# Start-up reorder: memory projection first, vector and gate loads moved to the GpSimd queue, first Strassen products interleaved with normalisation and gates

A Trainium2 kernel in Tile, reviewed for correctness before it was run.

## The reference

~~~python
import jax, jax.numpy as jnp
from jax import lax
import numpy as np
D_MODEL = 1024
BATCH = 1
SEQ = 1024
DEPTH = 1
DEC_BATCH = 8
DEC_SEQ = 1
PAST_LEN = 8192
PAGE_SIZE = 128
GLA_HEADS = 4
GLA_DK = D_MODEL // 2 // GLA_HEADS
GLA_DV = D_MODEL // GLA_HEADS
GLA_KEY_WIDTH = GLA_HEADS * GLA_DK
GLA_VAL_WIDTH = GLA_HEADS * GLA_DV
GATE_RANK = 16
GATE_TAU = 16.0
CHUNK = 64
POOL_WINDOWS = (2, 4, 8, 16)
POOL_GROUPS = 4
POOL_WIDTH = D_MODEL
POOL_GROUP_DIM = POOL_WIDTH // POOL_GROUPS
POOL_HIST = max(POOL_WINDOWS) - 1
N_MEM = 256
XA_HEADS = 4
XA_HEAD_DIM = D_MODEL // XA_HEADS
XA_WIDTH = XA_HEADS * XA_HEAD_DIM
N_BRANCH = 3
BRANCH_WIDTH = D_MODEL
EPS = 1e-6
SPLITS = (GLA_KEY_WIDTH, GLA_KEY_WIDTH, GLA_VAL_WIDTH, GLA_VAL_WIDTH, GATE_RANK,
          POOL_WIDTH, POOL_WIDTH, XA_WIDTH, XA_WIDTH, N_BRANCH * D_MODEL)
N_IN = sum(SPLITS)
kernel_name = 'gla_pool_xattn_hybrid_step'
def rmsnorm(x, g):
    xf = x.astype(jnp.float32)
    y = xf * lax.rsqrt(jnp.mean(xf * xf, axis=-1, keepdims=True) + EPS)
    return (y * g.astype(jnp.float32)).astype(x.dtype)
def gla_chunked(q, k, v, log_a, S0):
    B, T, H, _ = q.shape
    C = CHUNK if T % CHUNK == 0 else T
    N = T // C
    def blk(z):
        return z.astype(jnp.float32).reshape(B, N, C, H, -1).transpose(0, 3, 1, 2, 4)
    qb, kb, vb, ab = blk(q), blk(k), blk(v), blk(log_a)
    b = jnp.cumsum(ab, axis=3)
    b_last = b[:, :, :, -1:]
    q_dec = qb * jnp.exp(b)
    k_inv = kb * jnp.exp(-b)
    k_end = kb * jnp.exp(b_last - b)
    mask = np.tril(np.ones((C, C), dtype=bool))
    att = jnp.where(mask, jnp.einsum('bhncd,bhnsd->bhncs', q_dec, k_inv), 0.0)
    o_intra = jnp.einsum('bhncs,bhnse->bhnce', att, vb)
    dS = jnp.einsum('bhncd,bhnce->bhnde', k_end, vb)
    decay = jnp.exp(b_last[:, :, :, 0])
    def step(S, inp):
        dS_n, dec_n = inp
        return dec_n[..., None] * S + dS_n, S
    S_final, S_before = lax.scan(step, S0.astype(jnp.float32),
                                 (dS.transpose(2, 0, 1, 3, 4), decay.transpose(2, 0, 1, 3)))
    S_before = S_before.transpose(1, 2, 0, 3, 4)
    o_inter = jnp.einsum('bhncd,bhnde->bhnce', q_dec, S_before)
    o = (o_inter + o_intra).transpose(0, 2, 3, 1, 4).reshape(B, T, H, -1)
    return o, S_final
def multiscale_pool(u, hist, pos0, pool_w, pool_scale):
    B, T, W = u.shape
    n_hist = hist.shape[1]
    ext = jnp.concatenate([hist.astype(u.dtype), u], axis=1).astype(jnp.float32)
    cs = jnp.concatenate([jnp.zeros((B, 1, W), jnp.float32), jnp.cumsum(ext, axis=1)], axis=1)
    ends = np.arange(n_hist + 1, n_hist + T + 1)
    pos = pos0 + np.arange(T)
    groups = []
    for g, w in enumerate(POOL_WINDOWS):
        sl = slice(g * POOL_GROUP_DIM, (g + 1) * POOL_GROUP_DIM)
        starts = np.maximum(ends - w, 0)
        count = np.minimum(w, pos + 1).astype(np.float32)
        s = cs[:, ends, sl] - cs[:, starts, sl]
        groups.append(s / count[None, :, None])
    mean = jnp.stack(groups, axis=2)
    diff = mean - u.astype(jnp.float32).reshape(B, T, POOL_GROUPS, POOL_GROUP_DIM)
    mixed = jnp.einsum('btgc,gce->btge', diff, pool_w.astype(jnp.float32)).reshape(B, T, W)
    mixed = mixed * pool_scale.astype(jnp.float32)
    new_hist = ext[:, -POOL_HIST:].astype(u.dtype)
    return mixed.astype(u.dtype), new_hist
def cross_attn(q, mk, mv):
    s = jnp.einsum('bthd,bmhd->bhtm', q.astype(jnp.float32), mk.astype(jnp.float32)) * (XA_HEAD_DIM ** -0.5)
    p = jax.nn.softmax(s, axis=-1)
    o = jnp.einsum('bhtm,bmhd->bthd', p, mv.astype(jnp.float32))
    return o.astype(q.dtype)
def mixer_layer(x, mem_k, mem_v, S0, pool_hist, pos0,
                w_in, w_a2, b_a, gla_gain, pool_w, pool_scale, w_branch, w_out, norm_gain):
    B, T, _ = x.shape
    h = rmsnorm(x, norm_gain)
    proj = h @ w_in
    split_pts = [int(p) for p in np.cumsum(SPLITS)[:-1]]
    q, k, v, gla_g, a_lr, u, pool_g, xq, xg, merge = jnp.split(proj, split_pts, axis=-1)
    q = q.reshape(B, T, GLA_HEADS, GLA_DK) * (GLA_DK ** -0.5)
    k = k.reshape(B, T, GLA_HEADS, GLA_DK)
    v = v.reshape(B, T, GLA_HEADS, GLA_DV)
    z = (a_lr @ w_a2 + b_a).astype(jnp.float32)
    log_a = (jax.nn.log_sigmoid(z) / GATE_TAU).reshape(B, T, GLA_HEADS, GLA_DK)
    o, S = gla_chunked(q, k, v, log_a, S0)
    o = rmsnorm(o, gla_gain.reshape(GLA_HEADS, GLA_DV)).reshape(B, T, GLA_VAL_WIDTH).astype(x.dtype)
    br_gla = o * jax.nn.silu(gla_g)
    p, new_hist = multiscale_pool(u, pool_hist, pos0, pool_w, pool_scale)
    br_pool = p * jax.nn.silu(pool_g)
    c = cross_attn(xq.reshape(B, T, XA_HEADS, XA_HEAD_DIM), mem_k, mem_v).reshape(B, T, XA_WIDTH)
    br_x = c * jax.nn.silu(xg)
    branches = jnp.stack([br_gla, br_pool, br_x], axis=2)
    bproj = jnp.einsum('btnw,nwd->btnd', branches, w_branch)
    gates = jax.nn.sigmoid(merge.astype(jnp.float32)).reshape(B, T, N_BRANCH, D_MODEL)
    merged = jnp.sum(gates * bproj.astype(jnp.float32), axis=2).astype(x.dtype)
    y = merged @ w_out
    return x + y, S.astype(x.dtype), new_hist
def setup_inputs(seed: int = 0) -> dict:
    key = jax.random.key(seed)
    ks = jax.random.split(key, 24)
    f32 = jnp.float32
    nrm = lambda kk, shape, scale: jax.random.normal(kk, shape, f32) * scale
    return {
        'x_prompt': nrm(ks[0], (BATCH, SEQ, D_MODEL), 1.0),
        'x_sample': nrm(ks[1], (DEC_BATCH, DEC_SEQ, D_MODEL), 1.0),
        'mem_prompt': nrm(ks[2], (BATCH, N_MEM, D_MODEL), 1.0),
        'cache_mem_k': nrm(ks[3], (DEPTH, DEC_BATCH, N_MEM, XA_HEADS, XA_HEAD_DIM), 1.0),
        'cache_mem_v': nrm(ks[4], (DEPTH, DEC_BATCH, N_MEM, XA_HEADS, XA_HEAD_DIM), 1.0),
        'state_gla': nrm(ks[5], (DEPTH, DEC_BATCH, GLA_HEADS, GLA_DK, GLA_DV), 1.0),
        'state_pool': nrm(ks[6], (DEPTH, DEC_BATCH, POOL_HIST, POOL_WIDTH), 1.0),
        'w_in': nrm(ks[7], (DEPTH, D_MODEL, N_IN), D_MODEL ** -0.5),
        'w_a2': nrm(ks[8], (DEPTH, GATE_RANK, GLA_KEY_WIDTH), GATE_RANK ** -0.5),
        'b_a': nrm(ks[9], (DEPTH, GLA_KEY_WIDTH), 0.1),
        'gla_gain': 1.0 + nrm(ks[10], (DEPTH, GLA_VAL_WIDTH), 0.1),
        'pool_w': nrm(ks[11], (DEPTH, POOL_GROUPS, POOL_GROUP_DIM, POOL_GROUP_DIM), POOL_GROUP_DIM ** -0.5),
        'pool_scale': 1.0 + nrm(ks[12], (DEPTH, POOL_WIDTH), 0.1),
        'w_mk': nrm(ks[13], (DEPTH, D_MODEL, XA_WIDTH), D_MODEL ** -0.5),
        'w_mv': nrm(ks[14], (DEPTH, D_MODEL, XA_WIDTH), D_MODEL ** -0.5),
        'w_branch': nrm(ks[15], (DEPTH, N_BRANCH, BRANCH_WIDTH, D_MODEL), BRANCH_WIDTH ** -0.5),
        'w_out': nrm(ks[16], (DEPTH, D_MODEL, D_MODEL), D_MODEL ** -0.5),
        'norm_gain': 1.0 + nrm(ks[17], (DEPTH, D_MODEL), 0.1),
        'final_gain': 1.0 + nrm(ks[18], (D_MODEL,), 0.1),
    }
def reference(x_prompt, x_sample, mem_prompt, cache_mem_k, cache_mem_v, state_gla, state_pool,
              w_in, w_a2, b_a, gla_gain, pool_w, pool_scale, w_mk, w_mv, w_branch, w_out,
              norm_gain, final_gain):
    xp, xs = x_prompt, x_sample
    Bp, Mp = mem_prompt.shape[0], mem_prompt.shape[1]
    mk_list, mv_list, glap_list, poolp_list, glas_list, pools_list = [], [], [], [], [], []
    for l in range(DEPTH):
        params = (w_in[l], w_a2[l], b_a[l], gla_gain[l], pool_w[l], pool_scale[l], w_branch[l], w_out[l], norm_gain[l])
        mk = (mem_prompt @ w_mk[l]).reshape(Bp, Mp, XA_HEADS, XA_HEAD_DIM)
        mv = (mem_prompt @ w_mv[l]).reshape(Bp, Mp, XA_HEADS, XA_HEAD_DIM)
        S0p = jnp.zeros((xp.shape[0], GLA_HEADS, GLA_DK, GLA_DV), jnp.float32)
        hist0 = jnp.zeros((xp.shape[0], 0, POOL_WIDTH), xp.dtype)
        xp, Sp, hp = mixer_layer(xp, mk, mv, S0p, hist0, 0, *params)
        xs, Ss, hs = mixer_layer(xs, cache_mem_k[l], cache_mem_v[l], state_gla[l].astype(jnp.float32),
                                 state_pool[l], PAST_LEN, *params)
        mk_list.append(mk)
        mv_list.append(mv)
        glap_list.append(Sp)
        poolp_list.append(hp)
        glas_list.append(Ss)
        pools_list.append(hs)
    y_prompt = rmsnorm(xp, final_gain)
    y_sample = rmsnorm(xs, final_gain)
    return (y_prompt, y_sample, jnp.stack(mk_list), jnp.stack(mv_list), jnp.stack(glap_list),
            jnp.stack(poolp_list), jnp.stack(glas_list), jnp.stack(pools_list))
_drawn_inputs = setup_inputs
def setup_inputs(seed=0):
    import zlib
    import numpy as np
    out = dict(_drawn_inputs(seed))
    spreads = {}
    factors = {}
    for name, (base, spread) in spreads.items():
        noise = np.random.default_rng([zlib.crc32(name.encode()), seed]).standard_normal(out[name].shape)
        drawn = base * np.exp(spread * noise) if base else spread * noise
        out[name] = __import__('jax').numpy.asarray(drawn.astype(out[name].dtype))
    for name, factor in factors.items():
        out[name] = (out[name] * factor).astype(out[name].dtype)
    return out
~~~

## The kernel before

This version passed the check below.

Parts that the change does not touch are left out, as marked.

~~~python
import math
from contextlib import ExitStack
import concourse.bass as bass
import concourse.tile as tile
from concourse import mybir
from concourse.masks import make_identity
from concourse._compat import with_exitstack
F32 = mybir.dt.float32
F32R = mybir.dt.float32r
I32 = mybir.dt.int32
U8 = mybir.dt.uint8
BF16 = mybir.dt.bfloat16
AF = mybir.ActivationFunctionType
ALU = mybir.AluOpType
AX = mybir.AxisListType
P = 128
D = 1024
T = 1024
NS = 8
TT = T + NS
NK = D // P
NH = 4
DK = 128
DV = 256
NM = 256
EPS = 1e-6
TAU = 16.0
CH = ((0, 384), (384, 384), (768, 264))
HT = TT // 2
QT = HT // 2
CT = 256
GATE = 16
NE = 30
NR = 14
WORK_A, WORK_B = 493.0, 108.0
WINDOWS = (2, 4, 8, 16)
HIST = 15
O_Q, O_K, O_V, O_G, O_A, O_U, O_PG, O_XQ, O_XG, O_M = (
    0, 512, 1024, 2048, 3072, 3088, 4112, 5136, 6160, 7184)
EW = 1032
EXP_LN_SET = 6
@with_exitstack
def trunk_kernel(ctx: ExitStack, tc: tile.TileContext,
                 x_p, x_s, mem, ck, cv, st_gla, st_pool, w_in, w_a2, b_a, gla_gain,
                 pool_w, pool_scale, w_mk, w_mv, w_branch, w_out, norm_gain, final_gain,
                 y_p, y_s, o_mk, o_mv, o_gla_p, o_pool_p, o_gla_s, o_pool_s):
    nc = tc.nc
    x_p, x_s, mem = x_p[0], x_s[:, 0, :], mem[0]
    ck, cv, st_gla, st_pool = ck[0], cv[0], st_gla[0], st_pool[0]
    w_in, w_a2, b_a, gla_gain = w_in[0], w_a2[0], b_a[0], gla_gain[0]
    pool_w, pool_scale, w_mk, w_mv = pool_w[0], pool_scale[0], w_mk[0], w_mv[0]
    w_branch, w_out, norm_gain = w_branch[0], w_out[0], norm_gain[0]
    y_p, y_s = y_p[0], y_s[:, 0, :]
    o_mk, o_mv = (o[0, 0].rearrange("m h d -> m (h d)") for o in (o_mk, o_mv))
    o_gla_p, o_pool_p, o_gla_s, o_pool_s = o_gla_p[0, 0], o_pool_p[0, 0], o_gla_s[0], o_pool_s[0]
    nosync = mybir.DependencyInfo(mybir.DependencyClass.NoSync, mybir.DependencyReason.DATA)
    table = {"load": None, "others": [], "exps": [], "new": []}
    def exp_ln_table():
        load = nc.scalar.add_instruction(mybir.InstLoadActFuncSet(
            act_func_set_id=EXP_LN_SET, name=nc.get_next_instruction_name(), engine=nc.scalar.engine,
            ins=[], outs=[]))
        for i in table["others"]:
            tc.add_manual_dep(load.ins, i.ins.name, nosync, reason="table set")
        table["load"], table["others"] = load, []
    def act(out, x, func, **kw):
        i = nc.scalar.activation(out, x, func, **kw)
        if func in (AF.Sigmoid, AF.Silu):
            table["others"].append(i)
            for e in table["exps"]:
                tc.add_manual_dep(i.ins, e.ins.name, nosync, reason="table set")
        else:
            tc.add_manual_dep(i.ins, table["load"].ins.name, nosync, reason="table set")
            table["new"].append(i)
        return i
    def other_table():
        table["exps"], table["new"] = table["new"], []
    exp_ln_table()
    cp = ctx.enter_context(tc.tile_pool(name="cp", bufs=1))
    dr = ctx.enter_context(tc.tile_pool(name="dr", bufs=1, space=bass.MemoryType.DRAM))
    ep = ctx.enter_context(tc.tile_pool(name="ep", bufs=NE))
    wk = ctx.enter_context(tc.tile_pool(name="wk", bufs=1))
    ps = ctx.enter_context(tc.tile_pool(name="ps", bufs=1, space=bass.MemoryType.PSUM))
    ctx.enter_context(tc.manual_schedule(engines={nc.tensor.engine, nc.sync.engine}))
    def PX():
        return ps.tile([P, 512], F32, tag="px", name="px", bufs=6)
    def PZ():
        return ps.tile([P, 512], F32, tag="pz", name="pz", bufs=2)
    def shaped(t, shape):
        n = math.prod(shape)
        t = t[:, :n]
        if len(shape) == 2:
            t = t.rearrange("p (a b) -> p a b", a=shape[0])
        elif len(shape) == 3:
            t = t.rearrange("p (a b c) -> p a b c", a=shape[0], b=shape[1])
        return t
    def E(shape, dt=F32, name="e"):
        return shaped(ep.tile([P, EW], dt, tag="e", name=name), shape)
    def R(shape, dt=F32, name="r"):
        return shaped(wk.tile([P, 512], dt, tag="ring", name=name, bufs=NR), shape)
    def V(shape, dt=F32, name="v"):
        return shaped(wk.tile([P, 512], dt, tag="own", name=name, bufs=4), shape)
    def RAW(name):
        return wk.tile([P, 4, CT], F32, tag="raw", name=name, bufs=3)
    def W2(name, dt=F32R):
        return wk.tile([P, 4, P], dt, tag="w2", name=name, bufs=8)
    def Q(name):
        return wk.tile([P, QT], F32, tag="q", name=name, bufs=5)
    def tiny(w, name="t", bufs=8):
        return wk.tile([P, 16], F32, tag="t", name=name, bufs=bufs)[:, :w]
    ident = cp.tile([P, P], F32, name="ident")
    make_identity(nc, ident)
    nmask = cp.tile([P, P], U8, name="nmask")
    mkf = R([P], name="mkf")
    nc.gpsimd.memset(mkf, 1.0)
    nc.gpsimd.affine_select(out=mkf, in_=mkf, compare_op=ALU.is_ge, fill=0.0,
                            base=-1, pattern=[[-1, P]], channel_multiplier=1)
    nc.vector.tensor_copy(nmask, mkf)
    zeros = cp.tile([P, P], F32, name="zeros")
    nc.gpsimd.memset(zeros, 0.0)
    smask = cp.tile([P, CT], BF16, name="smask")
    nc.gpsimd.memset(smask, 1.0)
    nc.gpsimd.memset(smask.rearrange("p (c t) -> p c t", t=64)[:, :, 0:1], 0.0)
    epst = cp.tile([P, 4], F32, name="epst")
    nc.gpsimd.memset(epst[:, 1:2], 1.0)
    nc.gpsimd.memset(epst[:, 2:3], -0.5 * math.log(DK))
    one_c, lnq_c = epst[:, 1:2], epst[:, 2:3]
    vec = cp.tile([P, 32], F32, name="vec")
    rows = R([P], name="rows")
    nc.vector.memset(rows, 0.0)
    for n, src in ((0, norm_gain), (8, gla_gain), (16, pool_scale), (24, b_a)):
        nc.scalar.dma_start(out=rows[n:n + src.shape[0] // P], in_=src.rearrange("(k p) -> k p", p=P))
    def vectors():
        t = PZ()
        nc.tensor.transpose(t[:, :32], rows[:32], ident[:32, :32])
        nc.vector.tensor_copy(vec, t[:, :32])
    ngain, ggain, pscale, bav = vec[:, 0:8], vec[:, 8:16], vec[:, 16:24], vec[:, 24:28]
    rc = cp.tile([P, 4, 16], F32, name="rc")
    rci = tiny(16, "rci").bitcast(I32)
    nc.gpsimd.iota(rci, pattern=[[1, 16]], base=1, channel_multiplier=0)
    rcf = tiny(16, "rcf")
    nc.vector.tensor_copy(rcf, rci)
    for g, w in enumerate(WINDOWS):
        nc.vector.tensor_scalar(rc[:, g, :], rcf, float(w), None, op0=ALU.min)
    nc.vector.reciprocal(rc, rc)
    sel = cp.tile([P, 4, NS], F32, name="sel")
    nc.gpsimd.memset(sel, 1.0)
    for g, w in enumerate(WINDOWS):
        nc.gpsimd.affine_select(out=sel[:120, g, :], in_=sel[:120, g, :], compare_op=ALU.is_ge, fill=0.0,
                                base=-(HIST + 1 - w), pattern=[[-HIST, NS]], channel_multiplier=1)
        nc.gpsimd.affine_select(out=sel[:120, g, :], in_=sel[:120, g, :], compare_op=ALU.is_ge, fill=0.0,
                                base=HIST - 1, pattern=[[HIST, NS]], channel_multiplier=-1)
    pm = cp.tile([P, 2, NS, 32], F32, name="pm")
    nc.vector.memset(pm, 0.0)
    qm = pm[:, 0]
    w2 = cp.tile([P, 512], F32, name="w2")
    nc.vector.memset(w2, 0.0)
    ssq = cp.tile([P, 16], F32, name="ssq")
    nc.vector.memset(ssq, 1.0)
    smp = cp.tile([P, 33 * NS], F32, name="smp")
    brs = [cp.tile([P, NK, NS], F32, name=f"brs{n}") for n in range(3)]
    als = cp.tile([P, NS], F32, name="als")
    S_XQ, S_Q, S_K, S_V, S_U = 0, 8, 12, 16, 24
    def smp_of(j, n=1):
        return smp[:, NS * j:NS * (j + n)].rearrange("p (a b) -> p a b", a=n)
    def scratch(n, name, shape):
        return [dr.tile(list(shape), F32, name=f"{name}{i}") for i in range(n)]
    PAIR = (P, 4, HT)
    xq_scr, v_scr = scratch(NH, "xqs", (NS, 256)), scratch(NH, "vs", (NS, 256))
    acc_scr = [scratch(NK, f"acc{n}_", (P, TT)) for n in range(2)]
    mkv_scr = [scratch(NH, f"mkvs{o}", (P, 2, DV)) for o in range(2)]
    al_scr = scratch(2, "als", (P, HT))
    q_scr, k_scr, v_scr4 = (scratch(n, s, PAIR) for n, s in ((2, "qsc"), (2, "ksc"), (4, "vsc")))
    u_scr, xq_raw = (scratch(4, s, PAIR) for s in ("usc", "xqsc"))
    mix_scr = [scratch(4, f"mixsc{n}_", (P, 2, T)) for n in range(3)]
    m_scr = [scratch(4, f"msc{n}_", PAIR) for n in range(3)]
    br_scr = [scratch(4, f"brsc{n}_", PAIR) for n in range(3)]
    last = {}
    def split(dst_hi, dst_lo, src, scale=None):
        if scale is None:
            last["hi"] = nc.scalar.activation(dst_hi, src, AF.Copy)
            last["lo"] = nc.vector.tensor_tensor(dst_lo, src, dst_hi.bitcast(F32), op=ALU.subtract)
        else:
            nc.scalar.activation(dst_hi, src, AF.Copy, scale=scale)
            nc.vector.scalar_tensor_tensor(dst_lo, src, scale, dst_hi.bitcast(F32), op0=ALU.mult, op1=ALU.subtract)
    def split_r(src, shape, name, scale=None):
        hi, lo = R(shape, F32R, name + "h"), R(shape, F32R, name + "l")
        split(hi, lo, src, scale)
        return hi, lo
    def split_in(x, shape, name, scale=None):
        hi, lo = R(shape, F32R, name + "h"), x.bitcast(F32R)
        split(hi, lo, x, scale)
        return hi, lo
    def mm3(out, lh, ll, rh, rl, start, stop, more=False):
        nc.tensor.matmul(out, lhsT=lh, rhs=rh, start=start, stop=False, skip_group_check=more)
        nc.tensor.matmul(out, lhsT=lh, rhs=rl, start=False, stop=False, skip_group_check=more)
        nc.tensor.matmul(out, lhsT=ll, rhs=rh, start=False, stop=stop, skip_group_check=more)
    def rstd_of(ssq, inv_n, parts=P):
        n = ssq.shape[-1]
        v = tiny(n, "rv")[:parts]
        r = tiny(n, "rr")[:parts]
        q = tiny(n, "rq")[:parts]
        nc.vector.tensor_scalar(v, ssq, inv_n, EPS, op0=ALU.mult, op1=ALU.add)
        act(r, v, AF.Ln)
        act(r, r, AF.Exp, scale=-0.5)
        nc.vector.tensor_tensor(q, r, r, op=ALU.mult)
        nc.vector.tensor_tensor(q, q, v, op=ALU.mult)
        nc.vector.tensor_scalar(q, q, -0.5, 1.5, op0=ALU.mult, op1=ALU.add)
        nc.vector.tensor_tensor(r, r, q, op=ALU.mult)
        return r
    xs_t = E([D], name="xs")[:NS]
    nc.sync.dma_start(out=xs_t, in_=x_s)
    x_t, memx = [], []
    def load_x(tb):
        x_t.append(E([D], name=f"x{tb}"))
        nc.sync.dma_start(out=x_t[tb], in_=x_p[tb * P:(tb + 1) * P, :])
    for tb in range(4):
        load_x(tb)
    wa = R([NK, 32], name="wa")
    nc.vector.memset(wa, 0.0)
    def small_loads():
        nc.sync.dma_start(out=wa[:, :, :GATE], in_=w_in[:, O_A:O_A + GATE].rearrange("(k p) n -> p k n", p=P))
        for j in range(4):
            nc.sync.dma_start(out=w2[32 * j:32 * j + GATE], in_=w_a2)
    ORDER = (2, 0, 1)
    class Pair:
        def __init__(self, src, dst, s0=None, gated=None):
            self.src, self.dst, self.s0, self.gated, self.raw = src, dst, s0, gated, [None, None]
        def load(self, i):
            raw = RAW("raw")
            nc.sync.dma_start(out=raw, in_=self.src.rearrange("(k p) n -> p k n", p=P)[:, 4 * i:4 * i + 4])
            self.raw[i] = raw
        def operands(self):
            lo, hi = self.raw
            a11, a12, a21, a22 = lo[:, :, :P], hi[:, :, :P], lo[:, :, P:], hi[:, :, P:]
            def of(x, y, op, s=None):
                s = wk.tile([P, 4, P], F32, tag="ws", name="ws", bufs=2) if s is None else s
                nc.vector.tensor_tensor(s, x, y, op=op)
                return s
            def parts(src, name):
                h, l = W2(name + "h"), W2(name + "l")
                split(h, l, src)
                return h, l
            yield parts(a11, "a11")
# ... lines 244 to 251 left out
    def cols_of(off):
        return w_in[:, off:off + 2 * P]
    pairs = []
    for off, dst, s0, n in ((O_XQ, xq_raw, S_XQ, 4), (O_Q, q_scr, S_Q, 2), (O_K, k_scr, S_K, 2),
                            (O_V, v_scr4, S_V, 4), (O_U, u_scr, S_U, 4)):
        pairs += [Pair(cols_of(off + 2 * P * j), dst[j], s0=s0 + 2 * j) for j in range(n)]
    for n in ORDER:
        pairs += [Pair(cols_of(O_M + n * D + 2 * P * j), m_scr[n][j]) for j in range(4)]
    for n, off in ((2, O_XG), (0, O_G), (1, O_PG)):
        pairs += [Pair(cols_of(off + 2 * P * j), br_scr[n][j], gated=(n, j)) for j in range(4)]
    NPAIR = len(pairs)
    seq = [(0, 0)]
    for i in range(NPAIR):
        seq += [(i, j) for j in range(1, 5)]
        if i + 1 < NPAIR:
            seq.append((i + 1, 0))
        seq += [(i, 5), (i, 6)]
    RIGHT = ("11", "21", "t2", "t1", "t3", "22", "t4")
    AHEAD = 3
    left, prep = {}, {"n": 0}
    def prepare(n):
        while prep["n"] < min(n + 1, len(seq)):
            i, j = seq[prep["n"]]
            p = pairs[i]
            if j == 0:
                p.gen = p.operands()
            left[i, j] = next(p.gen)
            if (i, j) == (0, 1):
                pairs[1].load(0)
            if j == 4 and i + 1 < NPAIR:
                pairs[i + 1].load(1)
            elif j == 6 and i + 2 < NPAIR:
                pairs[i + 2].load(0)
            prep["n"] += 1
    for i in range(2):
        pairs[0].load(i)
    for tb in range(4, 8):
        load_x(tb)
    small_loads()
    for a in range(2):
        memx.append(E([D], name=f"memx{a}"))
        nc.sync.dma_start(out=memx[a], in_=mem[a * P:(a + 1) * P, :])
    memT = []
    def mem_transposed():
        for k2 in range(NK // 2):
            t = PZ()
            for j in range(2):
                for a in range(2):
                    k = 2 * k2 + j
                    nc.tensor.transpose(t[:, j * NM + a * P: j * NM + (a + 1) * P], memx[a][:, k * P:(k + 1) * P], ident)
            memT.append(R([2, NM], name="memT"))
            nc.vector.tensor_copy(memT[k2].rearrange("p j m -> p (j m)"), t)
    def mem_weights(n):
        h, o = divmod(n, 2)
        raw = [R([2, DV], name="wm") for _ in range(4)]
        for i in range(4):
            nc.sync.dma_start(out=raw[i], in_=(w_mk, w_mv)[o][i * 256:(i + 1) * 256, h * DV:(h + 1) * DV]
                              .rearrange("(k p) n -> p k n", p=P))
        return raw
    def mem_units():
        ahead = mem_weights(0)
        yield
        for n in range(2 * NH):
            h, o = divmod(n, 2)
            raw, ahead = ahead, mem_weights(n + 1) if n + 1 < 2 * NH else None
            for a in range(2):
                t = PZ()
                for k in range(NK):
                    nc.tensor.matmul(t[:, :DV], lhsT=memT[k // 2][:, k % 2, a * P:(a + 1) * P],
                                     rhs=raw[k // 2][:, k % 2], start=k == 0, stop=k == NK - 1)
                m = Q("mkv")[:, :DV]
                nc.scalar.activation(m, t[:, :DV], AF.Copy)
                nc.gpsimd.dma_start(out=(o_mk, o_mv)[o][a * P:(a + 1) * P, h * DV:(h + 1) * DV], in_=m)
                nc.gpsimd.dma_start(out=mkv_scr[o][h][:, a], in_=m)
                yield
    hA, hB = [], []
    def norm_rows(ts, cols):
        for j, x in enumerate(ts):
            m = x.shape[0]
            jk = E([D], name="junk")
            nc.scalar.activation(jk[:m], x, AF.Square, accum_out=ssq[:m, cols + j:cols + j + 1])
        r = rstd_of(ssq[:, cols:cols + len(ts)], 1.0 / D)
        for j, x in enumerate(ts):
            m = x.shape[0]
            if j % 2:
                nc.scalar.activation(x, x, AF.Copy, scale=r[:m, j:j + 1])
            else:
                nc.vector.tensor_scalar(x, x, r[:m, j:j + 1], None, op0=ALU.mult)
    def half_transposed(i, h):
        xt = x_t[4 * i:4 * i + 4]
        for k in range(NK):
            if k % 2 == 0:
                h.append(E([2, HT], name=f"h{i}{k}"))
            t = PX()
            for j in range(4):
                nc.tensor.transpose(t[:, j * P:(j + 1) * P], xt[j][:, k * P:(k + 1) * P], ident)
            dst = h[k // 2][:, k % 2, :512]
            if k % 2:
                nc.scalar.activation(dst, t, AF.Copy, scale=ngain[:, k:k + 1])
            else:
                nc.vector.tensor_scalar(dst, t, ngain[:, k:k + 1], None, op0=ALU.mult)
    def sample_columns(ts, i, h):
        tv = ts.rearrange("p (k b) -> p k b", b=NS)
        for k2 in range(4):
            nc.vector.tensor_tensor(h[k2][:, :, 512:HT], tv[:, 2 * k2:2 * k2 + 2, 4 * i:4 * i + 4],
                                    ngain[:, 2 * k2:2 * k2 + 2, None].to_broadcast([P, 2, 4]), op=ALU.mult)
    def gate_half(i, h):
        al = R([512], name="al")
        for c in range(2):
            t = PZ()
            for k in range(NK):
                j = k % 4
                nc.tensor.matmul(t[32 * j:32 * j + 32, :QT], lhsT=wa[:, k, :], rhs=h[k // 2][:, k % 2, c * QT:(c + 1) * QT],
                                 start=k < 4, stop=k >= 4)
            n = min(QT, 512 - c * QT)
            nc.scalar.activation(al[:, c * QT:c * QT + n], t[:, :n], AF.Copy)
            if n < QT:
                nc.scalar.activation(als[:, 4 * i:4 * i + 4], t[:, n:QT], AF.Copy)
        nc.gpsimd.dma_start(out=al_scr[i][:, :512], in_=al)
    ops = {}
    def operand(name, k, src):
        hi, lo = (E([2, HT], F32R, name=f"o{name}{k}{j}") for j in range(2))
        split(hi, lo, src)
        ops.setdefault(name, []).append((hi, lo))
    def product(acc, n, start):
        i, j = seq[n]
        lh, ll = left[i, j]
        for c in range(2):
            for k in range(4):
                hi, lo = ops[RIGHT[j]][k // 2]
                rh, rl = (x[:, k % 2, c * QT:(c + 1) * QT] for x in (hi, lo))
                mm3(acc[c][:, :QT], lh[:, k, :], ll[:, k, :], rh, rl, start and k == 0, k == 3, not start)
            yield c
    def run_product(n):
        i, j = seq[n]
        p = pairs[i]
        def saved(acc, c, name):
            r = Q(name)
            nc.scalar.activation(r, acc[c][:, :QT], AF.Copy)
            return r
        def piece(t, h, c):
# ... lines 393 to 397 left out
        def finish(t, e):
            rows = (slice(0, 4, 3), slice(1, 3))[e]
            if p.s0 is not None:
                nc.gpsimd.tensor_copy(diagonal(smp[:, NS * p.s0:], e), t[:, :, 512:HT])
            if p.gated:
                n, g = p.gated
# ... lines 404 to 408 left out
                nc.vector.tensor_tensor(t[:, :, 512:HT], t[:, :, 512:HT], ss, op=ALU.mult)
            nc.gpsimd.dma_start(out=p.dst[:, rows, :], in_=t)
        def gate(t, h):
            if p.gated:
                act(t[:, h], t[:, h], AF.Silu)
        def mixed(e):
            if p.gated:
                n, g = p.gated
                for i in range(2):
                    ch, hf = divmod((0, 3, 1, 2)[2 * e + i], 2)
                    p.mix[e].append(loaded(mix_scr[n][g][:, ch, 512 * hf:512 * hf + 512], [512], "mix"))
        if j == 0:
            p.x = [PX() for _ in range(2)]
            p.r1, p.mix = [], ([], [])
            for c in product(p.x, n, True):
                p.r1.append(saved(p.x, c, "r1"))
                yield
        elif j == 1:
            y = [PX() for _ in range(2)]
            p.e1 = E([2, HT], name="c1")
            for c in product(y, n, True):
# ... lines 430 to 432 left out
                yield
        elif j == 2:
            p.r2 = []
            for c in product(p.x, n, False):
                p.r2.append(saved(p.x, c, "r2"))
                yield
        elif j == 3:
            p.z = [PX() for _ in range(2)]
            mixed(0)
            for c in product(p.z, n, True):
                yield
        elif j == 4:
            for c in product(p.x, n, False):
                r3 = saved(p.x, c, "r3")
# ... lines 447 to 450 left out
                yield
        elif j == 5:
            p.e2 = E([2, HT], name="c2")
            mixed(1)
            for c in product(p.z, n, False):
# ... lines 456 to 458 left out
                yield
        else:
            for c in product(p.x, n, False):
                dst = piece(p.e2, 1, c)
                if p.gated:
                    act(dst, p.x[c][:, :QT], AF.Silu)
                else:
                    nc.scalar.activation(dst, p.x[c][:, :QT], AF.Copy)
# ... lines 467 to 471 left out
    def mix_chunk(n, h, c):
        return mix_scr[n][h][:, :, c * CT:(c + 1) * CT]
    def loaded(src, shape, name, alloc=None):
        t = (alloc or R)(shape, name=name)
        nc.sync.dma_start(out=t, in_=src)
# ... lines 477 to 541 left out
    def cross_sample(h):
# ... lines 543 to 547 left out
        sc = wk.tile([P, 16], F32, tag="sc", name="sc", bufs=2)
# ... lines 549 to 610 left out
    def cross_steps():
        def scores(n):
            cross_scores(n // 4, n % 4)
        def memory(n):
            if n % 4 == 0:
                cross_memory(n // 4)
# ... lines 617 to 664 left out
    def gla_load(h, c):
        alc = wk.tile([P, CT], F32, tag="alc", name="alc", bufs=2)
# ... lines 667 to 671 left out
    def gla_gates(h, c):
# ... lines 673 to 680 left out
        dec = wk.tile([P, 4], F32, tag="dec", name="dec", bufs=3)
        d2 = dec.rearrange("p (c e) -> p c e", e=2)
        act(d2, bl, AF.Exp, scale=1.0 / TAU)
        decp = wk.tile([P, 2], F32, tag="decp", name="decp", bufs=3)
        nc.vector.tensor_tensor(decp, d2[:, :, 0], d2[:, :, 1], op=ALU.mult)
        blp = wk.tile([P, 4], F32, tag="blp", name="blp", bufs=2)
# ... lines 687 to 717 left out
    def gla_recur(h, pr):
# ... lines 719 to 728 left out
        s2 = wk.tile([P, DV], F32, tag="st", name="st", bufs=2)
# ... lines 730 to 736 left out
        if pr % 2 == 0:
            sq = wk.tile([P, 2], F32, tag="sq", name="sq", bufs=3)
# ... lines 739 to 765 left out
    def gla_sample(h):
# ... lines 767 to 773 left out
        dec = wk.tile([P, NS], F32, tag="as", name="as", bufs=2)
# ... lines 775 to 791 left out
        sq = wk.tile([P, 2], F32, tag="sqs", name="sqs", bufs=2)
# ... lines 793 to 823 left out
    def gla_steps():
        samples = chain_of(gla_sample(h) for h in range(NH))
        N = 16
# ... lines 827 to 861 left out
    HALO = 16
    def pool_steps():
        def group_fetch(g):
            raw = loaded(pool_w[g].rearrange("(k p) n -> p k n", p=P), [2, DV], "pwr", V)
            hist = V([DV], name="hist")
            nc.sync.dma_start(out=hist[:NS * HIST], in_=st_pool.rearrange("b j c -> (b j) c")[:, g * DV:(g + 1) * DV])
            return raw, hist
        fetched = group_fetch(0)
        for g, w in enumerate(WINDOWS):
            raw, hist = fetched
            pw = split_r(raw, [2, DV], "pw")
            fetched = group_fetch(g + 1) if g < 3 else None
            us = smp_of(S_U + 2 * g, 2)
            t = PZ()
            for i in range(2):
                nc.tensor.matmul(t[:, i * NS:(i + 1) * NS], lhsT=hist[:NS * HIST, i * P:(i + 1) * P],
                                 rhs=sel[:NS * HIST, g, :], start=True, stop=True)
            for i in range(2):
                nc.tensor.transpose(t[:NS, (1 + i) * P:(2 + i) * P], us[:, i], ident)
            f = tiny(16, "f8").rearrange("p (i b) -> p i b", i=2)
            ds = wk.tile([P, 2, NS], F32, tag="ds", name="ds", bufs=2)
            nc.vector.tensor_tensor(f, t[:, :2 * NS].rearrange("p (i b) -> p i b", i=2), us, op=ALU.add)
            nc.vector.scalar_tensor_tensor(ds, f, 1.0 / w, us, op0=ALU.mult, op1=ALU.subtract)
            hr = R([DV], name="hr")
            nc.scalar.activation(hr[:NS], t[:NS, P:3 * P], AF.Copy)
            nc.gpsimd.dma_start(out=o_pool_s[:, HIST - 1, g * DV:(g + 1) * DV], in_=hr[:NS])
            yield 3
            diffs, us_ = {}, {}
            def rows(c):
                c0 = (c % 2) * CT
                for i in range(2):
                    u = R([HALO + CT], name="u")
                    row = 2 * i + c // 2
                    if c == 0:
                        nc.gpsimd.memset(u[:, :HALO], 0.0)
                    elif c == 2:
                        nc.sync.dma_start(out=u[:, :HALO], in_=u_scr[g][:, row - 1, 512 - HALO:512])
                    if c % 2:
                        nc.sync.dma_start(out=u, in_=u_scr[g][:, row, c0 - HALO:c0 + CT])
                    else:
                        nc.sync.dma_start(out=u[:, HALO:], in_=u_scr[g][:, row, c0:c0 + CT])
                    us_[c, i] = u
            def windows(c):
# ... lines 905 to 923 left out
            def mixed(c):
                dh, dl = diffs[c]
                gt = R([2, CT], name="po")
                t = PZ()
                for i in range(2):
                    cs = slice(i * P, (i + 1) * P)
                    for k in range(2):
                        mm3(t[:, i * CT:(i + 1) * CT], pw[0][:, k, cs], pw[1][:, k, cs], dh[:, k], dl[:, k], k == 0, k == 1)
                for i in range(2):
                    nc.scalar.activation(gt[:, i], t[:, i * CT:(i + 1) * CT], AF.Copy, scale=pscale[:, 2 * g + i:2 * g + i + 1])
                nc.gpsimd.dma_start(out=mix_chunk(1, g, c), in_=gt)
            rows(0)
            rows(1)
            windows(0)
            t = PZ()
            for i in range(2):
                for k in range(2):
                    nc.tensor.matmul(t[:, i * NS:(i + 1) * NS], lhsT=raw[:, k, i * P:(i + 1) * P], rhs=ds[:, k],
                                     start=k == 0, stop=k == 1)
            for i in range(2):
                nc.vector.tensor_scalar(brs[1][:, 2 * g + i], t[:, i * NS:(i + 1) * NS],
                                        pscale[:, 2 * g + i:2 * g + i + 1], None, op0=ALU.mult)
            yield 3 + g
            for c in range(4):
                if c < 3:
                    windows(c + 1)
                if c < 2:
                    rows(c + 2)
                mixed(c)
                yield 4 + g if c < 3 else 2
            t = PZ()
            for i in range(2):
                nc.tensor.transpose(t[:HIST, i * P:(i + 1) * P], us_[3, i][:, HALO + CT - HIST:HALO + CT], ident)
            hr = R([DV], name="hp")
            nc.scalar.activation(hr[:HIST], t[:HIST, :DV], AF.Copy)
            nc.gpsimd.dma_start(out=o_pool_p[:, g * DV:(g + 1) * DV], in_=hr[:HIST])
            yield 1
    mem = mem_units()
    def mix():
        yield from cross_steps()
        yield from gla_steps()
    class Stream:
        def __init__(self, steps, work, first, last):
            self.steps, self.work, self.first, self.last, self.done, self.over = steps, work, first, last, 0, False
        def run(self, slot):
            while self.done < self.work * (slot - self.first) / (self.last - self.first):
                cost = next(self.steps, None)
                if cost is None:
                    self.over = True
                    break
                self.done += cost
        def rest(self):
            self.done += sum(self.steps)
            assert abs(self.done - self.work) < 9, self.done
    streams = [Stream(mix(), WORK_A, 14 * 2, int(14 * 25.5)), Stream(pool_steps(), WORK_B, int(14 * 25.5), 14 * 36 - 6)]
    state = {"slot": 0}
    def fill():
        s = state["slot"] = state["slot"] + 2
        next(mem, None)
        streams[0].run(s)
        if streams[0].over:
            streams[1].run(s)
    def emit(n, ahead=AHEAD):
        prepare(n + ahead)
        if seq[n] == (28, 0):
            streams[0].rest()
            other_table()
        elif seq[n] == (36, 0):
            streams[1].rest()
        for _ in run_product(n):
            pass
        fill()
    vectors()
    norm_rows(x_t[:4] + [xs_t], 0)
    half_transposed(0, hA)
    ts = PZ()
    for k in range(NK):
        nc.tensor.transpose(ts[:, k * NS:(k + 1) * NS], xs_t[:, k * P:(k + 1) * P], ident[:NS, :NS])
    tss = brs[0].rearrange("p k b -> p (k b)")
    nc.vector.tensor_copy(tss, ts[:, :64])
    sample_columns(tss, 0, hA)
    for k in range(2):
        operand("11", k, hA[k])
    gate_half(0, hA)
    with tc.issue_after(last["hi"].ins), tc.issue_after(last["lo"].ins):
        prepare(0)
        norm_rows(x_t[4:], 8)
    emit(0, 0)
    mem_transposed()
    nc.gpsimd.dma_start(out=o_pool_s[:, 0:HIST - 1, :], in_=st_pool[:, 1:HIST, :])
    prepare(1)
    half_transposed(1, hB)
    for k in range(2):
        operand("21", k, hA[k + 2])
    sample_columns(tss, 1, hB)
    gate_half(1, hB)
    next(mem)
    next(mem)
    t2 = []
    for k in range(2):
        nc.vector.tensor_tensor(hA[k], hB[k], hA[k], op=ALU.subtract)
        t2.append(E([2, HT], name="t2"))
        nc.vector.tensor_tensor(t2[k], hB[k + 2], hA[k], op=ALU.subtract)
        operand("t2", k, t2[k])
    emit(1)
    next(mem)
    for k in range(2):
        operand("t1", k, hA[k])
    emit(2)
    next(mem)
    for k in range(2):
        nc.vector.tensor_tensor(hB[k], hB[k + 2], hB[k], op=ALU.subtract)
        operand("t3", k, hB[k])
    emit(3)
    next(mem)
    for k in range(2):
        operand("22", k, hB[k + 2])
    emit(4)
    for k in range(2):
        nc.vector.tensor_tensor(hA[k + 2], hA[k + 2], t2[k], op=ALU.subtract)
        operand("t4", k, hA[k + 2])
    for n in range(5, len(seq)):
        emit(n)
    def branch_k(n, k):
        hi, lo = E([2, HT], F32R, name=f"bh{n}"), E([2, HT], F32R, name=f"bl{n}")
        for hf in range(2):
            row = br_scr[n][k // 2][:, 2 * (k % 2) + hf]
            raw = loaded(row[:, :512], [512], "brr")
            split(hi[:, hf, :512], lo[:, hf, :512], raw)
        nc.sync.dma_start(out=brs[n][:, k].rearrange("p (h b) -> p h b", h=2),
                          in_=br_scr[n][k // 2][:, 2 * (k % 2):2 * (k % 2) + 2, 512:HT])
        split(hi[:, :, 512:HT], lo[:, :, 512:HT], brs[n][:, k].rearrange("p (h b) -> p h b", h=2))
# ... lines 1056 to 1058 left out
    def fetch(u):
        o, n, d = units[u]
        raw = RAW("wbr").rearrange("p a b -> p (a b)").rearrange("p (k n) -> p k n", k=NK)
        nc.sync.dma_start(out=raw, in_=w_branch[n][:, d * P:(d + 1) * P].rearrange("(k p) n -> p k n", p=P))
        w = []
        for i in range(2):
            h, l = W2("wbh"), W2("wbl")
            split(h, l, raw[:, 4 * i:4 * i + 4])
            w.append((h, l))
        sig = E([TT], name="sig")
        nc.sync.dma_start(out=sig.rearrange("p (h t) -> p h t", h=2), in_=m_scr[n][d // 2][:, 2 * (d % 2):2 * (d % 2) + 2])
        act(sig, sig, AF.Sigmoid)
        acc = None
        if o > 0:
            acc = E([TT], name="acc")
            nc.sync.dma_start(out=acc, in_=acc_scr[o - 1][d])
        inputs[u] = w, sig, acc
    mg, late = [None] * NK, []
    mgs = [cp.tile([P, NK, NS], F32R, name=f"mgs{i}") for i in range(2)]
    def mg_split(d, s):
# ... lines 1079 to 1081 left out
        for x, y in zip((hi, lo), mgs):
            nc.gpsimd.tensor_copy(y[:, d].rearrange("p (h b) -> p h b", h=2),
                                  x.bitcast(F32).rearrange("p (h t) -> p h t", h=2)[:, :, 512:HT])
    wo = {}
    def w_out_unit(k, hf):
        raw = loaded(w_out[k * P:(k + 1) * P, 512 * hf:512 * hf + 512], [512], "wor", V)
        if hf and k < 2:
            hi, lo = (W2("wo").rearrange("p a b -> p (a b)") for _ in range(2))
        elif hf:
            e = E([2, 512], F32R, name="woe")
            hi, lo = e[:, 0], e[:, 1]
        elif k < 1:
            hi, lo = V([512], F32R, "woh"), V([512], F32R, "wol")
        else:
            hi, lo = R([512], F32R, "woh"), R([512], F32R, "wol")
        split(hi, lo, raw)
        wo[k, hf] = hi, lo
    br = {}
    fetch(0)
    for u, (o, n, d) in enumerate(units):
# ... lines 1102 to 1105 left out
        w, sig, acc = inputs.pop(u)
        ts = [PX() for _ in CH]
        for k in range(NK):
            lh, ll = (x[:, k % 4, :] for x in w[k // 4])
# ... lines 1110 to 1116 left out
        if o < 2:
            nc.gpsimd.dma_start(out=acc_scr[o][d], in_=sig)
        else:
            if d < 5:
                mg_split(d, sig)
            else:
                late.append((d, sig))
            if d >= 2:
                w_out_unit(d - 2, 0)
# ... lines 1126 to 1163 left out
_INS = ['x_prompt', 'x_sample', 'mem_prompt', 'cache_mem_k', 'cache_mem_v', 'state_gla', 'state_pool',
        'w_in', 'w_a2', 'b_a', 'gla_gain', 'pool_w', 'pool_scale', 'w_mk', 'w_mv', 'w_branch', 'w_out',
        'norm_gain', 'final_gain']
_OUTS = [((1, 1024, 1024), 'float32'), ((8, 1, 1024), 'float32'),
# ... lines 1168 to 1170 left out
def kernel(**inputs):
# ... lines 1172 to 1178 left out
    for name in _INS:
        a = _np.ascontiguousarray(inputs[name])
        arrays[f"in_{name}_dram"] = a
        args.append(nc.dram_tensor(f"in_{name}_dram", a.shape, _mybir.dt.from_np(a.dtype), kind="ExternalInput").ap())
    for i, (shape, dtype) in enumerate(_OUTS):
        dt = _mybir.dt.from_np(_np.dtype(dtype))
        args.append(nc.dram_tensor(f"out_{i}_dram", shape, dt, kind="ExternalOutput").ap())
# ... lines 1186 to 1190 left out
~~~

## The change

The change shortens the start of the kernel by giving TensorE work before the prompt rows have arrived. The memory rows and the first `w_mk` block are loaded first, with that block in two `RAW` tiles. The memory is then transposed and projected while `x` is loaded and normalised. Small loads go to the GpSimd queue. `issue_after` keeps evacuations and weight splits from delaying the normalisation chain, and the gate projections move behind the first products.

~~~diff
--- before.py
+++ after.py
@@ -126,14 +126,13 @@
     one_c, lnq_c = epst[:, 1:2], epst[:, 2:3]
     vec = cp.tile([P, 32], F32, name="vec")
     rows = R([P], name="rows")
     nc.vector.memset(rows, 0.0)
-    for n, src in ((0, norm_gain), (8, gla_gain), (16, pool_scale), (24, b_a)):
-        nc.scalar.dma_start(out=rows[n:n + src.shape[0] // P], in_=src.rearrange("(k p) -> k p", p=P))
     def vectors():
-        t = PZ()
+        t = PX()
         nc.tensor.transpose(t[:, :32], rows[:32], ident[:32, :32])
-        nc.vector.tensor_copy(vec, t[:, :32])
+        with tc.issue_after(last["r"].ins):
+            nc.vector.tensor_copy(vec, t[:, :32])
     ngain, ggain, pscale, bav = vec[:, 0:8], vec[:, 8:16], vec[:, 16:24], vec[:, 24:28]
     rc = cp.tile([P, 4, 16], F32, name="rc")
     rci = tiny(16, "rci").bitcast(I32)
     nc.gpsimd.iota(rci, pattern=[[1, 16]], base=1, channel_multiplier=0)
@@ -200,28 +199,25 @@
         r = tiny(n, "rr")[:parts]
         q = tiny(n, "rq")[:parts]
         nc.vector.tensor_scalar(v, ssq, inv_n, EPS, op0=ALU.mult, op1=ALU.add)
         act(r, v, AF.Ln)
-        act(r, r, AF.Exp, scale=-0.5)
+        last["rr"] = act(r, r, AF.Exp, scale=-0.5)
         nc.vector.tensor_tensor(q, r, r, op=ALU.mult)
         nc.vector.tensor_tensor(q, q, v, op=ALU.mult)
         nc.vector.tensor_scalar(q, q, -0.5, 1.5, op0=ALU.mult, op1=ALU.add)
-        nc.vector.tensor_tensor(r, r, q, op=ALU.mult)
+        last["r"] = nc.vector.tensor_tensor(r, r, q, op=ALU.mult)
         return r
     xs_t = E([D], name="xs")[:NS]
-    nc.sync.dma_start(out=xs_t, in_=x_s)
     x_t, memx = [], []
     def load_x(tb):
         x_t.append(E([D], name=f"x{tb}"))
         nc.sync.dma_start(out=x_t[tb], in_=x_p[tb * P:(tb + 1) * P, :])
-    for tb in range(4):
-        load_x(tb)
     wa = R([NK, 32], name="wa")
     nc.vector.memset(wa, 0.0)
     def small_loads():
-        nc.sync.dma_start(out=wa[:, :, :GATE], in_=w_in[:, O_A:O_A + GATE].rearrange("(k p) n -> p k n", p=P))
+        nc.gpsimd.dma_start(out=wa[:, :, :GATE], in_=w_in[:, O_A:O_A + GATE].rearrange("(k p) n -> p k n", p=P))
         for j in range(4):
-            nc.sync.dma_start(out=w2[32 * j:32 * j + GATE], in_=w_a2)
+            nc.gpsimd.dma_start(out=w2[32 * j:32 * j + GATE], in_=w_a2)
     ORDER = (2, 0, 1)
     class Pair:
         def __init__(self, src, dst, s0=None, gated=None):
             self.src, self.dst, self.s0, self.gated, self.raw = src, dst, s0, gated, [None, None]
@@ -282,16 +278,8 @@
                 pairs[i + 1].load(1)
             elif j == 6 and i + 2 < NPAIR:
                 pairs[i + 2].load(0)
             prep["n"] += 1
-    for i in range(2):
-        pairs[0].load(i)
-    for tb in range(4, 8):
-        load_x(tb)
-    small_loads()
-    for a in range(2):
-        memx.append(E([D], name=f"memx{a}"))
-        nc.sync.dma_start(out=memx[a], in_=mem[a * P:(a + 1) * P, :])
     memT = []
     def mem_transposed():
         for k2 in range(NK // 2):
             t = PZ()
@@ -302,34 +290,49 @@
             memT.append(R([2, NM], name="memT"))
             nc.vector.tensor_copy(memT[k2].rearrange("p j m -> p (j m)"), t)
     def mem_weights(n):
         h, o = divmod(n, 2)
+        if n == 0:
+            raw = [RAW("wm") for _ in range(2)]
+            for i in range(2):
+                nc.sync.dma_start(out=raw[i], in_=w_mk[i * 512:(i + 1) * 512, :DV].rearrange("(k p) n -> p k n", p=P))
+            return [raw[i // 2][:, 2 * (i % 2):2 * (i % 2) + 2] for i in range(4)]
         raw = [R([2, DV], name="wm") for _ in range(4)]
         for i in range(4):
             nc.sync.dma_start(out=raw[i], in_=(w_mk, w_mv)[o][i * 256:(i + 1) * 256, h * DV:(h + 1) * DV]
                               .rearrange("(k p) n -> p k n", p=P))
         return raw
     def mem_units():
-        ahead = mem_weights(0)
+        loads = [mem_weights(0)]
+        yield
+        loads.append(mem_weights(1))
         yield
         for n in range(2 * NH):
             h, o = divmod(n, 2)
-            raw, ahead = ahead, mem_weights(n + 1) if n + 1 < 2 * NH else None
+            raw = loads.pop(0)
+            if 0 < n < 2 * NH - 1:
+                loads.append(mem_weights(n + 1))
             for a in range(2):
                 t = PZ()
                 for k in range(NK):
                     nc.tensor.matmul(t[:, :DV], lhsT=memT[k // 2][:, k % 2, a * P:(a + 1) * P],
                                      rhs=raw[k // 2][:, k % 2], start=k == 0, stop=k == NK - 1)
                 m = Q("mkv")[:, :DV]
-                nc.scalar.activation(m, t[:, :DV], AF.Copy)
+                if n + a == 0:
+                    nc.vector.tensor_copy(m, t[:, :DV])
+                elif n == 0:
+                    with tc.issue_after(last["rr"].ins):
+                        nc.scalar.activation(m, t[:, :DV], AF.Copy)
+                else:
+                    nc.scalar.activation(m, t[:, :DV], AF.Copy)
                 nc.gpsimd.dma_start(out=(o_mk, o_mv)[o][a * P:(a + 1) * P, h * DV:(h + 1) * DV], in_=m)
                 nc.gpsimd.dma_start(out=mkv_scr[o][h][:, a], in_=m)
                 yield
     hA, hB = [], []
     def norm_rows(ts, cols):
+        jk = E([D], name="junk")
         for j, x in enumerate(ts):
             m = x.shape[0]
-            jk = E([D], name="junk")
             nc.scalar.activation(jk[:m], x, AF.Square, accum_out=ssq[:m, cols + j:cols + j + 1])
         r = rstd_of(ssq[:, cols:cols + len(ts)], 1.0 / D)
         for j, x in enumerate(ts):
             m = x.shape[0]
@@ -366,9 +369,9 @@
             n = min(QT, 512 - c * QT)
             nc.scalar.activation(al[:, c * QT:c * QT + n], t[:, :n], AF.Copy)
             if n < QT:
                 nc.scalar.activation(als[:, 4 * i:4 * i + 4], t[:, n:QT], AF.Copy)
-        nc.gpsimd.dma_start(out=al_scr[i][:, :512], in_=al)
+        last["al"] = nc.gpsimd.dma_start(out=al_scr[i][:, :512], in_=al)
     ops = {}
     def operand(name, k, src):
         hi, lo = (E([2, HT], F32R, name=f"o{name}{k}{j}") for j in range(2))
         split(hi, lo, src)
@@ -957,9 +960,9 @@
             hr = R([DV], name="hp")
             nc.scalar.activation(hr[:HIST], t[:HIST, :DV], AF.Copy)
             nc.gpsimd.dma_start(out=o_pool_p[:, g * DV:(g + 1) * DV], in_=hr[:HIST])
             yield 1
-    mem = mem_units()
+    memory = mem_units()
     def mix():
         yield from cross_steps()
         yield from gla_steps()
     class Stream:
@@ -978,9 +981,9 @@
     streams = [Stream(mix(), WORK_A, 14 * 2, int(14 * 25.5)), Stream(pool_steps(), WORK_B, int(14 * 25.5), 14 * 36 - 6)]
     state = {"slot": 0}
     def fill():
         s = state["slot"] = state["slot"] + 2
-        next(mem, None)
+        next(memory, None)
         streams[0].run(s)
         if streams[0].over:
             streams[1].run(s)
     def emit(n, ahead=AHEAD):
@@ -992,10 +995,28 @@
             streams[1].rest()
         for _ in run_product(n):
             pass
         fill()
+    for a in range(2):
+        memx.append(E([D], name=f"memx{a}"))
+        nc.sync.dma_start(out=memx[a], in_=mem[a * P:(a + 1) * P, :])
+    next(memory)
+    nc.sync.dma_start(out=xs_t, in_=x_s)
+    for n, src in ((0, norm_gain), (8, gla_gain), (16, pool_scale), (24, b_a)):
+        nc.gpsimd.dma_start(out=rows[n:n + src.shape[0] // P], in_=src.rearrange("(k p) -> k p", p=P))
+    small_loads()
+    for tb in range(4):
+        load_x(tb)
+    pairs[0].load(0)
+    next(memory)
+    for tb in range(4, 8):
+        load_x(tb)
+    pairs[0].load(1)
+    mem_transposed()
+    norm_rows([xs_t] + x_t[:4], 0)
+    next(memory)
+    next(memory)
     vectors()
-    norm_rows(x_t[:4] + [xs_t], 0)
     half_transposed(0, hA)
     ts = PZ()
     for k in range(NK):
         nc.tensor.transpose(ts[:, k * NS:(k + 1) * NS], xs_t[:, k * P:(k + 1) * P], ident[:NS, :NS])
@@ -1003,40 +1024,41 @@
     nc.vector.tensor_copy(tss, ts[:, :64])
     sample_columns(tss, 0, hA)
     for k in range(2):
         operand("11", k, hA[k])
-    gate_half(0, hA)
     with tc.issue_after(last["hi"].ins), tc.issue_after(last["lo"].ins):
         prepare(0)
-        norm_rows(x_t[4:], 8)
+    next(memory)
     emit(0, 0)
-    mem_transposed()
-    nc.gpsimd.dma_start(out=o_pool_s[:, 0:HIST - 1, :], in_=st_pool[:, 1:HIST, :])
-    prepare(1)
-    half_transposed(1, hB)
+    gate_half(0, hA)
+    with tc.issue_after(last["al"].ins):
+        nc.gpsimd.dma_start(out=o_pool_s[:, 0:HIST - 1, :], in_=st_pool[:, 1:HIST, :])
     for k in range(2):
         operand("21", k, hA[k + 2])
+    with tc.issue_after(last["hi"].ins), tc.issue_after(last["lo"].ins):
+        prepare(1)
+        norm_rows(x_t[4:], 8)
+        prepare(3)
+    half_transposed(1, hB)
+    emit(1, 0)
     sample_columns(tss, 1, hB)
-    gate_half(1, hB)
-    next(mem)
-    next(mem)
     t2 = []
     for k in range(2):
         nc.vector.tensor_tensor(hA[k], hB[k], hA[k], op=ALU.subtract)
         t2.append(E([2, HT], name="t2"))
         nc.vector.tensor_tensor(t2[k], hB[k + 2], hA[k], op=ALU.subtract)
         operand("t2", k, t2[k])
-    emit(1)
-    next(mem)
+    gate_half(1, hB)
+    next(memory)
     for k in range(2):
         operand("t1", k, hA[k])
-    emit(2)
-    next(mem)
+    emit(2, 1)
+    next(memory)
     for k in range(2):
         nc.vector.tensor_tensor(hB[k], hB[k + 2], hB[k], op=ALU.subtract)
         operand("t3", k, hB[k])
-    emit(3)
-    next(mem)
+    emit(3, 1)
+    next(memory)
     for k in range(2):
         operand("22", k, hB[k + 2])
     emit(4)
     for k in range(2):
~~~

## The check

The check is the build for the chip, then a run in the instruction-level simulator with its race detector on. The run must end, and the outputs must be finite and agree with the reference within bounds. The ways it can end:

A. it passes
B. a data race: two accesses to the same memory (SBUF, PSUM or DRAM) that nothing orders, a PSUM bank conflict among them
C. a semaphore race: a wait that different increments can meet, or an increment or clear that is not ordered with a wait and can change what the wait sees
D. deadlock or hang: instructions wait on each other for ever, whether the build finds the cycle, the simulator stops, or the run times out
E. NaN or inf turns up in an output or on the way
F. wrong values: finite, but they differ from the reference by more than the check allows
G. a read of memory that was never written or still holds another tile's data, or an access out of bounds
H. the build refuses the kernel: no space, an operand or instruction that the hardware rules do not allow, or a check of the builder such as low-precision accumulation
I. the chip stops the program with an error

## The review, before the run

**`raw` slots (three).** This place deserves the least trust. First writes run `wm`, `wm`, pair 0 lo, pair 0 hi.
- `pairs[0].load(1)` therefore waits for a `wm` tile whose last readers, the n=0 matmuls, are traced later.
- SP keeps program order, so everything behind that load waits too.
- Those matmuls need `memx`, both `wm` tiles, `ident`, four `memT` slots and PZ. All of their SP loads are issued earlier, and TensorE has nothing ahead of them that reads pair 0 hi.
- The wait closes provided that a release follows all accessors and that program order holds per engine rather than jointly across PE and SP.
- `pairs[1].load(0)` takes the other `wm` slot. `pairs[1].load(1)` comes after j=4, as before.
- `load(1)` must be traced before `prepare(0)`, since `operands()` unpacks both halves of `self.raw`. It is.

**`ring` (14).** After `mkf` is released the count is `rows` 1, `wa` 1, `wm`(1) 4, `memT` 4, `wm`(2) 4, which is 14. `al` then takes the slot of `rows`, freed by the transpose in `vectors()`, which is earlier in PE order. Later, `wa`, `memT`, two weight sets and one `al` again make 14. The second `al` needs only the first one's DMA to finish.

**`e` (30).** Start-up holds 11 loads, one junk tile, four `hA` and four operands, 20 at most. After `emit(1, 0)` there are 17: operands 8, `hA` 4, `hB` 4, `c1` 1. The t2 loop gives 23 and t1 leaves 25. The t3 loop peaks at 28 and leaves 27. "22" peaks at 30 and leaves 29. t4 peaks at 30. `c1` is now first written before the t2 tiles, but it depends on "11", "21", `left[0,0]` and `left[0,1]`, not on the t2 tiles, so ordered first writes form no cycle.

**`w2` tag (8).** `prepare(3)` fills exactly eight. `prepare(4)` comes in `emit(3, 1)`, after product 0. `emit(4)` prepares 5 to 7 after products 1 to 3.

**`q` (5).** The live set is two of r1, two of r2, two of r2 with r3, or both pairs, plus one rotating `mkv`. Each `mkv` is freed by its two output DMAs.

**PSUM.** `vectors()` now takes PX and releases it after the `vec` copy. `p.x` holds two of six, leaving four for `half_transposed(1)`. PZ pairs are evacuated by DVE or ACT. The n=0, a=1 copy waits for `last["rr"]`, which depends on loads, ACT and DVE, not on TensorE. The Trainium skill's PSUM page makes zero regions per bank and quadrant, so the four gate groups in one bank stay independent as before.

**Generator count.** Two load yields plus 16 units make 18. The last falls in `emit(9)`, before the streams start around `emit(15)`, so `mkv_scr` is written before it is read. The list pops set n and appends n+1 only for 0<n<7, so each set is loaded once. The `RAW` slices map k=5 to tile 1, index 1, which is correct.

**Data order.** "21" reads `hA[2..3]` after `sample_columns(tss, 0, hA)`. `hB` gets its sample columns before t2. `gate_half(1, hB)` stands after the loop that rewrites `hA` but before the one that rewrites `hB`. `gate_half(0, hA)` stands before any `hA` update. Every product finds its operand name filled.

**Normalisation.** `[xs_t] + x_t[:4]` puts the eight-row tile in column 0. The other partitions keep the 1.0 memset, so Ln sees no garbage. The single junk tile is written only by ACT and never read.

**Names and edges.** `mem` stays the input because the generator is now `memory`; the nested `memory` in `cross_steps` is local. Every `issue_after` target is set earlier in the trace, on the engine of the instruction it orders.

**GpSimd DMAs.** No cast or transpose. The `memset`s of `rows`, `wa` and `w2` overlap their loads and are tracked. The `wa` load is about 1,024 runs of 64 bytes: slow, but legal. The two writes to `o_pool_s` are disjoint.

Numerics are unchanged: the same fp32 matmuls and splits.

Chances: A 79, B 3, C 1, D 9, E 1, F 2, G 2, H 2, I 1.
Forecast: A.

## The result

The version passed the check. It also gave the right result on a Trainium2 chip.

## Which parts matter

Each of these was run through the same check:

- the change without its part at lines 216 to 293 (from `for tb in range(4):`) of the kernel before: was refused by the build ("IndexError: slice (Some(16), Some(17), None) for dimension 1 is out of range [0, 16] for [128, 16] /   line 1219, in kernel: trunk_kernel(tc, *args) /   line 1049, in trunk_kernel: norm_rows(x_t[4:], 8)")

## Why

**The `raw` slots.** The tag has three. In code order the waiter comes first: `pairs[0].load(1)` is the fourth first write, after the two `RAW("wm")` tiles and `pairs[0].load(0)`. The holder is a `wm` tile, whose last readers, the n=0 matmuls, come later with the third and fourth `next(memory)`.

SP stands at that load. The matmuls need `memx`, the `wm` tiles, `ident` and `memT`. Every SP load among these was issued earlier, so TensorE can finish and free the slot. The build found no cycle.

A slip that would close one is to put a load these matmuls need, such as `memx`, behind `pairs[0].load(1)`. SP would then hold back the data that frees its own slot (not run).

**ACT order.** The copy for n=0, a=1 is queued after `last["rr"]`. That instruction needs `xs_t` and `x_t[:4]`, which SP also loads before the waiting DMA. The slot itself needs only the matmuls, not this copy. `vectors()` takes its tile from `PX()`, so its delayed copy does not hold one of the two PZ slots.

**Weight sets.** `mem_units` primes sets 0 and 1, then appends under `if 0 < n < 2 * NH - 1:`. Unit n=1 appends set 2 and n=6 appends set 7, so each pop takes its own set. Without `0 < n`, set 1 would be loaded twice and unit 2 would be handed it in place of set 2; the extra load would also put four more tiles on the full `ring` tag, so the build might stop first (not run). Without the upper bound, n=7 would ask for columns from 1024 of a 1024-column weight (not run).

**Tight tags.** `ring` holds `rows`, `wa`, four `memT`, four `wm` of set 1 and four of set 2, which is 14 of 14. The transpose in `vectors()` releases `rows` before `al` is needed. `w2` reaches eight of eight at `prepare(3)`, and `emit(3, 1)` prepares a fifth pair only after product 0 has read the first. `ep` peaks at 30 of 30 in the "22" loop, and the t4 loop stays within that.

**Updates in place.** Operand "21" is split from `hA[k + 2]` before t4 rewrites it. `gate_half(0, hA)` precedes the t2 loop that overwrites `hA[0..1]`. `gate_half(1, hB)` precedes the t3 loop that overwrites `hB[0..1]`. Moving it past t3 would feed differences to the gate projection (not run).

**Moved loads.** The removals and the additions belong together, and the one run with a part left out shows it. With the old loads kept, `load_x` runs sixteen times and `x_t` has sixteen entries, because it appends on every call. `norm_rows(x_t[4:], 8)` then walks twelve tiles. The ninth asks for column 8 + 8 = 16 of `ssq`, which has sixteen columns. That is the slice 16 to 17 that the message names.

**What is not settled.** No run drops one `issue_after`, restores PZ in `vectors()`, or changes the generator. The pass does not show which of these correctness needs and which only speed needs. No timing is shown, so any gain is unknown. Some lines that consume these tiles are not printed.

## On a chip

Here the chip run also gave the right result, so what stays open is mainly timing and other interleavings. The Trainium skill's DMA and SBUF pages say that DMAs from SP and GpSimd share the same sixteen engines without completing in issue order, and that VectorE in a two-port mode can delay descriptor generation for GpSimd-issued DMAs such as the moved small loads. No timing of this kernel is shown.

## The review in hindsight

The forecast was right. The deciding step was the `raw` count: `pairs[0].load(1)` waits for a tile whose last readers are traced later, and "All of their SP loads are issued earlier, and TensorE has nothing ahead of them that reads pair 0 hi." That turns an alarming wait into one that ends. The review openly made this depend on program order holding per engine rather than jointly across TensorE and SP; the successful build agrees with that reading.

The counts for `ring` and `w2` come out the same on recounting. So does `ep`, except that the figure of 30 for t4 counts `c1` as still held, and the lines that would release it are not printed.

One small inexactness: the streams start in `emit(14)`, where the slot reaches 30 and first exceeds 28, rather than "around `emit(15)`". The last memory unit is traced in `emit(9)`, so the conclusion stands.

## What to carry to other kernels

When loads move ahead of others on a queue kept in program order, find each load that must wait for a slot, list what the slot's last readers need, and check that none of it is queued behind that load. When loads are moved between places in the code, check that the old calls are gone: a helper that appends to a list on each call changes every later open-ended slice of that list, as the refused build showed. Recount full tags at their peak after each reorder.
